# A change to a kernel

A Trainium2 kernel in Tile. Each change is traced through the code before it is run; then its result is given, and at the end why.

## The inputs

From the reference program:

~~~python
D_MODEL = 1024
BATCH = 1
SEQ = 1024
DEPTH = 2
N_MIXERS = 4
N_PER_MIXER = tuple((DEPTH - m + N_MIXERS - 1) // N_MIXERS for m in range(N_MIXERS))
PLE_DIM = 256
ROPE_THETA = 10000.0
EPS = 1e-6
Q_BLOCK = 128
D_FF = (-((-8 * D_MODEL) // 3) + 255) // 256 * 256
GLA_HEADS = 4
GLA_DK = D_MODEL // 2
GLA_DV = D_MODEL
GLA_HK = GLA_DK // GLA_HEADS
GLA_HV = GLA_DV // GLA_HEADS
GLA_RANK = 16
GLA_TAU = 16.0
GLA_CHUNK = 64
GLA_IN = 2 * GLA_DK + 2 * GLA_DV + 2 * GLA_RANK
DIFF_HEAD_DIM = 64
DIFF_HEADS = D_MODEL // (2 * DIFF_HEAD_DIM)
DIFF_IN = 3 * D_MODEL
SSD_D_INNER = 2 * D_MODEL
SSD_HEAD_DIM = 64
SSD_HEADS = SSD_D_INNER // SSD_HEAD_DIM
SSD_GROUPS = 8
SSD_STATE = 128
SSD_CONV = 5
SSD_CHUNK = 128
SSD_CONV_DIM = SSD_D_INNER + 2 * SSD_GROUPS * SSD_STATE
SSD_IN = SSD_D_INNER + SSD_CONV_DIM + 2 * SSD_HEADS
DIL_PAIRS = ((128, 1), (512, 4), (2048, 16))
DIL_GROUPS = len(DIL_PAIRS)
DIL_HEADS = 16
DIL_HEAD_DIM = 64
DIL_IN = 3 * DIL_GROUPS * DIL_WIDTH
~~~

The reference program's inputs, by name, type and shape:

~~~text
x: float32 [1, 1024, 1024]
p: float32 [2, 1, 1024, 256]
norm_mix: float32 [2, 1024]
norm_ffn: float32 [2, 1024]
ffn_w_in: float32 [2, 1024, 5632]
ffn_w_out: float32 [2, 2816, 1024]
ple_norm: float32 [2, 1024]
ple_w_gate: float32 [2, 1024, 1024]
ple_w_proj: float32 [2, 256, 1024]
gla_w_in: float32 [1, 1024, 3104]
gla_w_gate_f: float32 [1, 16, 512]
gla_b_gate_f: float32 [1, 512]
gla_w_gate_b: float32 [1, 16, 512]
gla_b_gate_b: float32 [1, 512]
gla_g_out: float32 [1, 256]
gla_w_out: float32 [1, 1024, 1024]
diff_w_in: float32 [1, 1024, 3072]
diff_g_q: float32 [1, 2, 64]
diff_g_k: float32 [1, 2, 64]
diff_lam_q1: float32 [1, 64]
diff_lam_k1: float32 [1, 64]
diff_lam_q2: float32 [1, 64]
diff_lam_k2: float32 [1, 64]
diff_g_sub: float32 [1, 128]
diff_w_out: float32 [1, 1024, 1024]
ssd_w_in: float32 [0, 1024, 6208]
ssd_conv_w: float32 [0, 5, 4096]
ssd_conv_b: float32 [0, 4096]
ssd_dt_bias_f: float32 [0, 32]
ssd_a_log_f: float32 [0, 32]
ssd_dt_bias_b: float32 [0, 32]
ssd_a_log_b: float32 [0, 32]
ssd_d: float32 [0, 32]
ssd_g_norm: float32 [0, 2048]
ssd_w_out: float32 [0, 2048, 1024]
dil_w_in: float32 [0, 1024, 9216]
dil_g_q: float32 [0, 3, 64]
dil_g_k: float32 [0, 3, 64]
dil_w_out: float32 [0, 1024, 1024]
~~~

## The kernel

This version passes the check below.

~~~python
import itertools
import math
from contextlib import ExitStack
import concourse.bass as bass
import concourse.tile as tile
from concourse import mybir
from concourse._compat import with_exitstack
F32 = mybir.dt.float32
F32R = mybir.dt.float32r
U32 = mybir.dt.uint32
AF = mybir.ActivationFunctionType
ALU = mybir.AluOpType
AX = mybir.AxisListType
PSUM = bass.MemoryType.PSUM
DRAM = bass.MemoryType.DRAM
P = 128
S = 1024
D = 1024
KT = D // P
NT = S // P
DFF = 2816
NJ = DFF // P
NG = NJ // 2
EPS = 1e-6
GH = 4
GDV = 256
CH = 64
NC = S // CH
TAU = 16.0
Q_SCALE = 128 ** -0.5
PACE = 3.1
DH = 8
LAMBDA_INIT = 0.8 - 0.6 * math.exp(-0.3)
ATT_SCALE = 64 ** -0.5
ALL = slice(None)
def f32(ap):
    return ap.bitcast(F32)
def sl(i, n=P):
    return slice(i * n, (i + 1) * n)
def both(pair, *idx):
    return pair[0][idx], pair[1][idx]
@with_exitstack
def kernel_body(
    ctx: ExitStack,
    tc: tile.TileContext,
    x, p, norm_mix, norm_ffn, ffn_w_in, ffn_w_out, ple_norm, ple_w_gate, ple_w_proj,
    gla_w_in, gla_w_gate_f, gla_b_gate_f, gla_w_gate_b, gla_b_gate_b, gla_g_out, gla_w_out,
    diff_w_in, diff_g_q, diff_g_k, diff_lam_q1, diff_lam_k1, diff_lam_q2, diff_lam_k2,
    diff_g_sub, diff_w_out,
    c_ident, c_mask, c_rope,
    out,
    dbg=None,
):
    nc = tc.nc
    x = x[0]
    out = out[0]
    const = ctx.enter_context(tc.tile_pool(name="const", bufs=1))
    praw = ctx.enter_context(tc.tile_pool(name="praw", bufs=4))
    pw = ctx.enter_context(tc.tile_pool(name="pw", bufs=6))
    ph = ctx.enter_context(tc.tile_pool(name="ph", bufs=8))
    tiny = ctx.enter_context(tc.tile_pool(name="tiny", bufs=4))
    psA = ctx.enter_context(tc.tile_pool(name="psA", bufs=2, space=PSUM))
    psB = ctx.enter_context(tc.tile_pool(name="psB", bufs=4, space=PSUM))
    dram = ctx.enter_context(tc.tile_pool(name="dram", bufs=1, space=DRAM))
    ident = const.tile([P, P], F32, name="ident")
    nc.sync.dma_start(ident, c_ident)
    identr = const.tile([P, P], F32R, name="identr")
    nc.vector.tensor_copy(identr, ident)
    mhalf = const.tile([P, 8], F32, name="mhalf")
    nc.vector.memset(mhalf, -0.5)
    def ptA(name):
        return psA.tile([P, 2, 512], F32, tag="A", name=name)
    def ptB(name):
        return psB.tile([P, 512], F32, tag="B", name=name)
    def ht(name, shape=None):
        return ph.tile([P] + (shape or [D]), F32, tag="h", name=name)
    def rawt(name, shape=None):
        return praw.tile([P] + (shape or [D]), F32, tag="raw", name=name)
    def open_pool(name, side="left"):
        return tc.alloc_tile_pool(name=name, bufs=1, side=side, reuse_waits="tile")
    def hi_lo(src, hi, lo, lo_eng=None):
        nc.scalar.copy(hi, src)
        (lo_eng or nc.vector).tensor_tensor(lo, src, f32(hi), ALU.subtract)
    def load_w(fill, shape, name, pool=None, tag="w", bufs=6, lo_eng=None):
        raw = rawt(name + "_raw", shape)
        for dst, src in fill(raw):
            nc.sync.dma_start(dst, src)
        hi = (pool or pw).tile([P] + shape, F32R, tag=tag, name=name + "_hi", bufs=bufs)
        lo = (pool or pw).tile([P] + shape, F32R, tag=tag, name=name + "_lo", bufs=bufs)
        hi_lo(raw, hi, lo, lo_eng or nc.gpsimd)
        return hi, lo
    def w_cols(w, k0, nk, c0, ncol):
        return w[k0 * P:(k0 + nk) * P, c0:c0 + ncol].rearrange("(k p) f -> p k f", p=P)
    def load_cols(w, k0, nk, c0, ncol, name):
        return load_w(lambda r: [(r, w_cols(w, k0, nk, c0, ncol))], [nk, ncol], name)
    def mm3(ps, lhs, rhs, start, stop):
        (lh, ll), (rh, rl) = lhs, rhs
        nc.tensor.matmul(ps, lh, rl, start=start, stop=False)
        nc.tensor.matmul(ps, ll, rh, start=False, stop=False)
        nc.tensor.matmul(ps, lh, rh, start=False, stop=stop)
    def rstd_of(ss, n, scale, name):
        r = tiny.tile([P, n], F32, tag=f"rstd{n}", name=name)
        nc.gpsimd.tensor_scalar(r, ss, scale, EPS, ALU.mult, ALU.add)
        nc.gpsimd.tensor_tensor(r, r, mhalf[:, :n], op=ALU.pow)
        return r
    def load_g(row, name):
        g = const.tile([P, D], F32, tag="grow", name=name)
        nc.sync.dma_start(g, row.partition_broadcast(P))
        return g
    def transpose_t(xn, hi, lo, name):
        for j in range(2):
            ps = ptB(f"{name}_tp{j}").rearrange("p (k t) -> p k t", t=P)
            for i in range(4):
                nc.tensor.transpose(ps[:, i, :], xn[:, sl(j * 4 + i)], ident)
            hi_lo(ps, hi[:, sl(j, 4), :], lo[:, sl(j, 4), :])
    def norm_t(h, g, hilo, name):
        xn = rawt(name + "_xn")
        ss = tiny.tile([P, 1], F32, tag="ss", name=name + "_ss")
        nc.scalar.activation(xn, h, AF.Square, accum_out=ss)
        r = rstd_of(ss, 1, 1.0 / D, name + "_r")
        nc.vector.scalar_tensor_tensor(xn, h, r, g, ALU.mult, ALU.mult)
        transpose_t(xn, hilo[0], hilo[1], name)
    def half_tiles(pool, half, name):
        return tuple(pool.tile([P, KT, 512], F32R, tag=f"x{half}{i}", name=f"{name}{half}{i}") for i in range(2))
    def hx_t(hx, t):
        return both(hx[t // 4], ALL, ALL, sl(t % 4))
    def hx_kt(hx, k, t):
        return both(hx[t // 4], ALL, k, sl(t % 4))
    def hx_k(hx, k, half):
        return both(hx[half], ALL, k)
    def dump(i, h):
        if dbg is not None:
            for t in range(NT):
                nc.sync.dma_start(dbg[i, sl(t), :], h[t])
    def gla(hx, hx_pool, norm_half):
        w_in, w_out = gla_w_in[0], gla_w_out[0]
        pool = open_pool("gla")
        mf = pool.tile([P, P], F32, name="mf")
        nc.sync.dma_start(mf, c_mask)
        reset = pool.tile([P, 512], F32, name="reset")
        nc.vector.memset(reset, 1.0)
        nc.vector.memset(reset.rearrange("p (c i) -> p c i", i=P)[:, :, 0:1], 0.0)
        scores = pool.tile([P, NT, P], F32, name="scores")
        ob = pool.tile([P, NT, GDV], F32, name="ob")
        wg = pool.tile([64, 512], F32, name="wg")
        nc.gpsimd.memset(wg, 0.0)
        nc.sync.dma_start(wg[0:16, :], gla_w_gate_f[0])
        nc.sync.dma_start(wg[32:48, :], gla_w_gate_b[0])
        bg = const.tile([P, 2, GH], F32, name="bg")
        nc.sync.dma_start(bg[:, 0, :], gla_b_gate_f[0].rearrange("(h p) -> p h", p=P))
        nc.sync.dma_start(bg[:, 1, :], gla_b_gate_b[0].rearrange("(h p) -> p h", p=P))
        gout = pool.tile([P, GDV], F32, name="gout")
        nc.sync.dma_start(gout, gla_g_out[0].partition_broadcast(P))
        rs = const.tile([P, GH, NT], F32, name="rs")
        o_dram = dram.tile([S, D], F32, name="o_dram")
        r_dram = dram.tile([S, D], F32, name="r_dram")
        zT = pool.tile([64, S], F32, name="zT")
        zraw = rawt("wz_raw", [KT, 64])
        nc.vector.memset(zraw, 0.0)
        for i in range(2):
            nc.sync.dma_start(zraw[:, :, 32 * i:32 * i + 16], w_cols(w_in, 0, KT, 3072 + 16 * i, 16))
        wz = tuple(pw.tile([P, KT, 64], F32R, tag="w", name=f"wz{i}") for i in range(2))
        hi_lo(zraw, wz[0], wz[1], nc.gpsimd)
        for half in range(2):
            norm_half(half)
            ps = ptB(f"z{half}")
            for k in range(KT):
                mm3(ps[:64, :], both(wz, ALL, k), hx_k(hx, k, half), k == 0, k == KT - 1)
            nc.scalar.copy(zT[:, sl(half, 512)], ps[:64, :])
        qT, kT, vt, gate = {}, {}, {}, {}
        class W:
            def __init__(self, c0, ncol, name):
                self.c0, self.ncol, self.name = c0, ncol, name
                self.nk = 1024 // ncol
                self.raw, self.pair = {}, {}
            def load(self):
                for i in range(KT // self.nk):
                    self.raw[i] = rawt(f"{self.name}_raw{i}", [self.nk, self.ncol])
                    nc.sync.dma_start(self.raw[i], w_cols(w_in, i * self.nk, self.nk, self.c0, self.ncol))
            def split(self, i):
                pair = tuple(pw.tile([P, self.nk, self.ncol], F32R, tag="w", name=f"{self.name}_{i}{j}") for j in range(2))
                raw = self.raw.pop(i)
                nc.scalar.copy(pair[0], raw)
                for c in (sl(0, self.nk // 2), sl(1, self.nk // 2)):
                    nc.gpsimd.tensor_tensor(pair[1][:, c], raw[:, c], f32(pair[0][:, c]), ALU.subtract)
                self.pair[i] = pair
            def parts(self):
                return range(KT // self.nk)
            def at(self, k):
                return both(self.pair[k // self.nk], ALL, k % self.nk)
        def trans_proj(w, dst, key, nm):
            t = ht(nm + "T", [2, 512])
            dst[key] = t.rearrange("p a b -> p (a b)")
            ps = ptA(nm + "ps")
            for half in range(2):
                for k in range(KT):
                    mm3(ps[:, half, :], w.at(k), hx_k(hx, k, half), k == 0, k == KT - 1)
                    yield 0.65
            nc.scalar.copy(t, ps)
        def tok_proj(w, emit, nm):
            for g in range(NT - 2, -1, -2):
                ps = ptA(nm + f"ps{g}").rearrange("p a (b f) -> p (a b) f", f=GDV)
                for i in (1, 0):
                    for k in range(KT):
                        mm3(ps[:, i, :], hx_kt(hx, k, g + i), w.at(k), k == 0, k == KT - 1)
                        if k % 2:
                            yield 0.65
                emit(g, ps[:, 0:2, :])
        def v_out(h):
            def emit(t, ps):
                v = pool.tile([P, 2, GDV], F32, tag="v", name=f"v{h}_{t}", bufs=7)
                nc.scalar.copy(v, ps)
                vt[h, t], vt[h, t + 1] = v[:, 0, :], v[:, 1, :]
            return emit
        def r_out(h):
            def emit(t, ps):
                r = pool.tile([P, 2, GDV], F32, tag="r", name=f"r{h}_{t}", bufs=2)
                nc.scalar.copy(r, ps)
                nc.sync.dma_start(r_dram[t * P:(t + 2) * P, sl(h, GDV)].rearrange("(b p) f -> p b f", p=P), r)
            return emit
        def jobs(names):
            offs = {"q": (0, P), "k": (512, P), "v": (1024, GDV), "r": (2048, GDV)}
            ws = [W(offs[n][0] + h * offs[n][1], offs[n][1], f"w{n}{h}") for n, h in names]
            ws[0].load()
            for i in ws[0].parts():
                ws[0].split(i)
            for j, (n, h) in enumerate(names):
                w = ws[j]
                nxt = ws[j + 1] if j + 1 < len(ws) else None
                if n in "qk":
                    gen = trans_proj(w, qT if n == "q" else kT, h, f"{n}{h}")
                else:
                    gen = tok_proj(w, (v_out if n == "v" else r_out)(h), f"{n}{h}")
                todo = []
                if nxt:
                    nxt.load()
                    todo = list(nxt.parts())
                    free = 6 - 2 * len(list(w.parts()))
                    early, todo = todo[:free // 2], todo[free // 2:]
                else:
                    early = []
                total = 32 if n in "vr" else 16
                for c, cost in enumerate(gen):
                    if early and c >= 2:
                        nxt.split(early.pop(0))
                    yield cost
                for i in early + todo:
                    nxt.split(i)
        def gates(h, d):
            B = ht(f"B{h}_{d}")
            bias = bg[:, d, h:h + 1]
            r32 = slice(32 * d, 32 * d + 32)
            tmps = []
            for half in range(2):
                ps = ptB(f"gps{h}{d}{half}")
                nc.tensor.matmul(ps, wg[r32, sl(h)], zT[r32, sl(half, 512)], start=True, stop=True)
                tmp = rawt(f"gt{h}{d}{half}", [2, 512])
                tmps.append(tmp)
                nc.scalar.activation(tmp[:, 0, :], ps, AF.Abs, bias=bias)
                nc.vector.tensor_scalar(tmp[:, 1, :], ps, bias, 0.0, ALU.add, ALU.min)
                nc.scalar.activation(tmp[:, 0, :], tmp[:, 0, :], AF.Exp, scale=-1.0)
                yield
            for tmp in tmps:
                nc.scalar.activation(tmp[:, 0, :], tmp[:, 0, :], AF.Ln, bias=1.0)
            yield
            for tmp in tmps:
                nc.gpsimd.tensor_tensor(tmp[:, 1, :], tmp[:, 1, :], tmp[:, 0, :], ALU.subtract)
            yield
            for half, tmp in enumerate(tmps):
                la = tmp[:, 1, :]
                Bh = B[:, sl(half, 512)]
                if d == 0:
                    nc.vector.tensor_tensor_scan(Bh, reset, la, 0.0, ALU.mult, ALU.add)
                else:
                    nc.vector.tensor_tensor_scan(Bh[:, ::-1], reset, la[:, ::-1], 0.0, ALU.mult, ALU.add)
            yield
            Bt = B.rearrange("p (t i) -> p t i", i=P)
            one = lambda i: Bt[:, :, i:i + 1].rearrange("p t i -> p (t i)")
            mid, end = one(CH - 1 + d), one(P - 1 if d == 0 else 0)
            m = pool.tile([P, 3, NT], F32, tag="mid", name=f"mid{h}_{d}", bufs=4)
            nc.gpsimd.tensor_scalar(m[:, 0, :], mid, 1.0 / TAU, None, ALU.mult)
            nc.gpsimd.tensor_scalar(m[:, 1, :], mid, -1.0 / TAU, None, ALU.mult)
            nc.gpsimd.tensor_tensor(m[:, 2, :], end, mid, ALU.subtract)
            a, nxt = (slice(0, NT - 1), slice(1, NT))[::1 - 2 * d]
            nc.gpsimd.tensor_tensor(m[:, 2, a], m[:, 2, a], mid[:, nxt], ALU.add)
            yield
            nc.scalar.activation(m[:, 2, :], m[:, 2, :], AF.Exp, scale=1.0 / TAU)
            gate[h, d] = (B, m)
        st = {}
        cur = {}
        def prep(h, d, t):
            B, m = gate[h, d]
            nm = f"{h}_{d}_{t}"
            ts = sl(t)
            ex = pool.tile([P, 2, P], F32, tag="ex", name="ex" + nm, bufs=2)
            nc.scalar.activation(ex[:, 0, :], B[:, ts], AF.Exp, scale=1.0 / TAU, bias=m[:, 1, t:t + 1])
            nc.scalar.activation(ex[:, 1, :], B[:, ts], AF.Exp, scale=-1.0 / TAU, bias=m[:, 0, t:t + 1])
            nc.vector.scalar_tensor_tensor(ex[:, 0, :], qT[h][:, ts], Q_SCALE, ex[:, 0, :], ALU.mult, ALU.mult)
            nc.vector.tensor_tensor(ex[:, 1, :], kT[h][:, ts], ex[:, 1, :], ALU.mult)
            qk = tuple(pool.tile([P, 2, P], F32R, tag=f"qk{i}", name=f"qk{i}{nm}", bufs=3) for i in range(2))
            hi_lo(ex, qk[0], qk[1])
            vv = tuple(pool.tile([P, GDV], F32R, tag=f"vv{i}", name=f"vv{i}{nm}", bufs=2) for i in range(2))
            st["x", h, d, t] = (ex, qk, vv)
        def score(h, d, t):
            ex, qk, vv = st["x", h, d, t]
            nm = f"{h}_{d}_{t}"
            ps = ptB("kups" + nm)
            nc.tensor.transpose(ps[:, :P], ex[:, 1, :], ident)
            ku = tuple(pool.tile([P, P], F32R, tag=f"ku{i}", name=f"ku{i}{nm}", bufs=2) for i in range(2))
            sp = ptB("sps" + nm)
            mm3(sp[:, :P], both(qk, ALL, 1), both(qk, ALL, 0), True, True)
            hi_lo(ps[:, :P], ku[0], ku[1])
            hi_lo(vt[h, t], vv[0], vv[1])
            st["k", h, d, t] = ku
            if d == 1:
                nc.scalar.copy(scores[:, t, :], sp[:, :P])
            else:
                nc.vector.copy_predicated(scores[:, t, :], mf.bitcast(U32), sp[:, :P])
                pT = tuple(pool.tile([P, P], F32R, tag=f"p{i}", name=f"p{i}{nm}", bufs=2) for i in range(2))
                hi_lo(scores[:, t, :], pT[0], pT[1])
                st["p", h, d, t] = pT
        def update(h, d, t, last):
            ex, qk, vv = st["x", h, d, t]
            ku = st.pop(("k", h, d, t))
            nm = f"{h}_{d}_{t}"
            st["s", h, d, t] = cur.get((h, d))
            if last:
                return
            alpha = gate[h, d][1][:, 2, t:t + 1]
            ups = ptB("ups" + nm)
            mm3(ups[:, :GDV], ku, vv, True, True)
            w = pool.tile([P, GDV], F32, tag="wst", name="wst" + nm, bufs=2)
            if (h, d) in cur:
                pw_, pal, _ = cur[h, d]
                nc.vector.scalar_tensor_tensor(w, pw_, pal, ups[:, :GDV], ALU.mult, ALU.add)
            else:
                nc.vector.tensor_copy(w, ups[:, :GDV])
            s2 = tuple(pool.tile([P, GDV], F32R, tag=f"s{i}", name=f"s{i}{nm}", bufs=2) for i in range(2))
            nc.scalar.activation(s2[0], w, AF.Copy, scale=alpha)
            nc.vector.scalar_tensor_tensor(s2[1], w, alpha, f32(s2[0]), ALU.mult, ALU.subtract)
            cur[h, d] = (w, alpha, s2)
        def output(h, d, t):
            ex, qk, vv = st.pop(("x", h, d, t))
            state = st.pop(("s", h, d, t))
            nm = f"{h}_{d}_{t}"
            if d == 1 and state is None:
                return
            ops = ptB("ops" + nm)[:, :GDV]
            if d == 0:
                mm3(ops, st.pop(("p", h, d, t)), vv, True, state is None)
            if state is not None:
                mm3(ops, both(qk, ALL, 0), state[2], d == 1, True)
            if d == 1:
                nc.scalar.copy(ob[:, t, :], ops)
                return
            o = pool.tile([P, GDV], F32, tag="o", name="o" + nm, bufs=2)
            if t == NT - 1:
                nc.vector.tensor_copy(o, ops)
            else:
                nc.vector.tensor_tensor(o, ob[:, t, :], ops, ALU.add)
            nc.scalar.activation(ops, o, AF.Square, accum_out=rs[:, h, t:t + 1])
            nc.gpsimd.tensor_tensor(o, o, gout, ALU.mult)
            nc.sync.dma_start(o_dram[sl(t), sl(h, GDV)], o)
        def run(gen):
            for _ in gen:
                pass
        run(gates(0, 1))
        run(gates(0, 0))
        run(jobs([("q", 0), ("k", 0), ("v", 0)]))
        steps = [(h, d, t) for h in range(GH) for d in (1, 0)
                 for t in (range(NT) if d == 0 else range(NT - 1, -1, -1))]
        filler = jobs([("q", 1), ("k", 1), ("v", 1), ("r", 0), ("q", 2), ("k", 2), ("v", 2),
                       ("q", 3), ("k", 3), ("v", 3), ("r", 1), ("r", 2)])
        due = 0.0
        def pump(amount):
            nonlocal due
            due += amount
            while due > 0:
                c = next(filler, None)
                if c is None:
                    return
                due -= c
        E = mybir.EngineType
        with tc.manual_schedule(engines={E.PE, E.DVE, E.Activation, E.Pool}):
            prep(*steps[0])
            gg = None
            for i in range(len(steps) + 1):
                now = steps[i] if i < len(steps) else None
                was = steps[i - 1] if i else None
                if i + 1 < len(steps):
                    prep(*steps[i + 1])
                if now:
                    if i % 16 == 1 and now[0] + 1 < GH:
                        gg = itertools.chain(gates(now[0] + 1, 1), gates(now[0] + 1, 0))
                    score(*now)
                pump(PACE * 0.4)
                if was:
                    update(*was, last=(i - 1) % 16 in (7, 15))
                if gg is not None and i % 16 >= 1:
                    next(gg, None)
                    if i % 16 == 14:
                        run(gg)
                pump(PACE * 0.3)
                if was:
                    h = was[0]
                    output(*was)
                    if i % 16 == 0:
                        nc.gpsimd.tensor_scalar(rs[:, h, :], rs[:, h, :], 1.0 / GDV, EPS, ALU.mult, ALU.add)
                        nc.gpsimd.tensor_tensor(rs[:, h, :], rs[:, h, :], mhalf, op=ALU.pow)
                pump(PACE * 0.3)
            run(filler)
        run(jobs([("r", 3)]))
        pool.release()
        hx_pool.release()
        pool = open_pool("glao")
        wo = [load_w(lambda r, k=k: [(r, w_out[sl(k), :])], [D], f"gwo{k}", pool, f"wo{k}", 2,
                     nc.vector if k % 2 else nc.gpsimd) for k in range(KT)]
        hs, gated = [], {}
        for t in range(NT):
            h = ht(f"h{t}")
            nc.sync.dma_start(h, x[sl(t), :])
            hs.append(h)
        def gate_t(t):
            o, r = rawt(f"go{t}o", [GH, GDV]), rawt(f"go{t}r", [GH, GDV])
            nc.sync.dma_start(o.rearrange("p a b -> p (a b)"), o_dram[sl(t), :])
            nc.sync.dma_start(r.rearrange("p a b -> p (a b)"), r_dram[sl(t), :])
            nc.scalar.activation(r, r, AF.Silu)
            for h in range(GH):
                nc.vector.scalar_tensor_tensor(o[:, h, :], o[:, h, :], rs[:, h, t:t + 1], r[:, h, :], ALU.mult, ALU.mult)
            return o.rearrange("p a b -> p (a b)")
        return hs, out_tiles(hs, wo, gate_t, "go"), pool
    def out_tiles(hs, wo, source, nm):
        src, pair = {}, {}
        for i in range(NT + 2):
            if i < NT:
                src[i] = source(i)
            if 1 <= i <= NT:
                pair[i - 1] = tuple(pw.tile([P, KT, P], F32R, tag="w", name=f"{nm}t{i}{j}") for j in range(2))
                transpose_t(src.pop(i - 1), pair[i - 1][0], pair[i - 1][1], f"{nm}t{i - 1}")
            if i >= 2:
                t = i - 2
                ps = ptA(f"{nm}{t}")
                for n in range(2):
                    for k in range(KT):
                        mm3(ps[:, n, :], both(pair[t], ALL, k), both(wo[k], ALL, sl(n, 512)), k == 0, k == KT - 1)
                h2 = hs[t].rearrange("p (a b) -> p a b", b=512)
                nc.vector.tensor_tensor(h2, h2, ps, ALU.add)
                yield t
    def ffn(layer, hs, hx, hx_pool):
        w_in, w_out = ffn_w_in[layer], ffn_w_out[layer]
        left = open_pool(f"ffn{layer}")
        acts, wos = {}, {}
        def in_proj(j):
            nm = f"f{layer}_{j}"
            ws = [load_cols(w_in, 0, KT, c + j * P, P, f"{nm}w{i}") for i, c in enumerate((0, DFF))]
            pair = tuple(left.tile([P, S], F32R, tag="act", name=f"{nm}a{i}", bufs=6) for i in range(2))
            wos[j] = load_w(lambda r: [(r, w_out[sl(j), :])], [D], nm + "o", left, "wo", 4)
            sil = left.tile([P, 2, 512], F32, tag="sil", name=nm + "sil", bufs=2)
            pss = []
            for w in ws:
                ps = ptA(nm + "ps")
                for half in range(2):
                    for k in range(KT):
                        mm3(ps[:, half, :], both(w, ALL, k), hx_k(hx, k, half), k == 0, k == KT - 1)
                pss.append(ps)
            for half in range(2):
                nc.scalar.activation(sil[:, half, :], pss[0][:, half, :], AF.Silu)
                nc.vector.tensor_tensor(sil[:, half, :], sil[:, half, :], pss[1][:, half, :], ALU.mult)
                hi_lo(sil[:, half, :], pair[0][:, sl(half, 512)], pair[1][:, sl(half, 512)])
            acts[j] = pair
        def out_tile(g, t):
            for n in range(2):
                ps = ptB(f"f{layer}o{g}_{t}_{n}")
                cs = sl(n, 512)
                for i, j in enumerate((2 * g, 2 * g + 1)):
                    mm3(ps, both(acts[j], ALL, sl(t)), both(wos[j], ALL, cs), i == 0, i == 1)
                nc.vector.tensor_tensor(hs[t][:, cs], hs[t][:, cs], ps, ALU.add)
        for j in range(NJ):
            in_proj(j)
            if j >= 2 and j % 2 == 0:
                for t in range(NT):
                    out_tile(j // 2 - 1, t)
        hx_pool.release()
        def tiles():
            for t in range(NT):
                out_tile(NG - 1, t)
                yield t
        return tiles(), left
    def ple_weights(layer):
        right = open_pool(f"plew{layer}", "right")
        wgt = [load_w(lambda r, k=k: [(r, ple_w_gate[layer][sl(k), :])], [D], f"pg{layer}{k}", right, f"pg{k}", 2)
               for k in range(KT)]
        wpr = [load_w(lambda r, k=k: [(r, ple_w_proj[layer][sl(k), :])], [D], f"pp{layer}{k}") for k in range(2)]
        return right, wgt, wpr
    def ple_norm_t(layer, h, g, t, scr):
        nm = f"pn{layer}{t}"
        pair = tuple(scr.tile([P, KT, P], F32R, tag=f"pn{i}", name=f"{nm}{i}", bufs=2) for i in range(2))
        norm_t(h, g, pair, nm)
        pt = scr.tile([P, 256], F32, tag="pt", name=nm + "pt", bufs=2)
        nc.sync.dma_start(pt, p[layer, 0][sl(t), :])
        ps = ptB(nm + "pps")
        for i in range(2):
            nc.tensor.transpose(ps[:, sl(i)], pt[:, sl(i)], ident)
        pp = tuple(scr.tile([P, 256], F32R, tag=f"pp{i}", name=f"{nm}pp{i}", bufs=2) for i in range(2))
        hi_lo(ps[:, 0:256], pp[0], pp[1])
        return pair, pp
    def ple_t(layer, h, t, normed, wgt, wpr, scr):
        nm = f"pl{layer}{t}"
        pair, pp = normed
        sig = scr.tile([P, 2, 512], F32, tag="sig", name=nm + "sig")
        ps = ptA(nm + "g")
        for n in range(2):
            for k in range(KT):
                mm3(ps[:, n, :], both(pair, ALL, k), both(wgt[k], ALL, sl(n, 512)), k == 0, k == KT - 1)
            nc.scalar.activation(sig[:, n, :], ps[:, n, :], AF.Sigmoid)
        for n in range(2):
            pps = ptB(f"{nm}p{n}")
            for k in range(2):
                mm3(pps, both(pp, ALL, sl(k)), both(wpr[k], ALL, sl(n, 512)), k == 0, k == 1)
            nc.vector.tensor_tensor(sig[:, n, :], sig[:, n, :], pps, ALU.mult)
            nc.vector.tensor_tensor(h[:, sl(n, 512)], h[:, sl(n, 512)], sig[:, n, :], ALU.add)
    def diff(hx, close_hx, h_dram):
        w_in, w_out = diff_w_in[0], diff_w_out[0]
        pool = open_pool("diff")
        o_dram = dram.tile([S, D], F32, name="od_dram")
        gd = const.tile([P, D], F32, tag="grow", name="gd")
        gqk, gsub = gd[:, 0:256], gd[:, 256:384]
        nc.sync.dma_start(gqk[:, 0:128], diff_g_q[0].rearrange("a b -> (a b)").partition_broadcast(P))
        nc.sync.dma_start(gqk[:, 128:256], diff_g_k[0].rearrange("a b -> (a b)").partition_broadcast(P))
        nc.vector.tensor_scalar(gqk[:, 0:128], gqk[:, 0:128], ATT_SCALE, None, ALU.mult)
        nc.sync.dma_start(gsub, diff_g_sub[0].partition_broadcast(P))
        nc.vector.tensor_scalar(gsub, gsub, 1.0 - LAMBDA_INIT, None, ALU.mult)
        lam = rawt("lam", [6, 64])
        for i, a in enumerate((diff_lam_q1, diff_lam_q2, diff_lam_k1, diff_lam_k2)):
            nc.sync.dma_start(lam[:, i, :], a[0].partition_broadcast(P))
        nc.vector.tensor_tensor(lam[:, 4:6, :], lam[:, 0:2, :], lam[:, 2:4, :], ALU.mult)
        ls = const.tile([P, 2], F32, name="ls")
        nc.vector.tensor_reduce(ls, lam[:, 4:6, :], AX.X, ALU.add)
        nc.scalar.activation(ls, ls, AF.Exp)
        neglam = const.tile([P, 1], F32, name="neglam")
        nc.vector.tensor_tensor(neglam, ls[:, 1:2], ls[:, 0:1], ALU.subtract)
        nc.vector.tensor_scalar(neglam, neglam, -LAMBDA_INIT, None, ALU.add)
        N = DH * NT
        wq, wv, kst, qs, vs, st = {}, {}, {}, {}, {}, {}
        raws = {}
        v_dram = dram.tile([S, D], F32, name="v_dram")
        g4 = lambda z: z.rearrange("p (g d) -> p g d", d=64)
        sw = lambda z: z.rearrange("p (g s d) -> p g s d", s=2, d=32)
        def v_load(b, i):
            if b < 4:
                raws["v", b, i] = r = rawt(f"dwv{b}{i}_raw", [4, 256])
                nc.sync.dma_start(r, w_cols(w_in, 4 * i, 4, 2 * D + b * 256, 256))
        def v_split(b, i):
            if b >= 4:
                return
            raw = raws.pop(("v", b, i))
            wv[b, i] = tuple(ht(f"dwv{b}{i}{j}", [4, 256]) for j in range(2))
            hi, lo = (w.bitcast(F32R) for w in wv[b, i])
            nc.scalar.copy(hi, raw)
            nc.gpsimd.tensor_tensor(lo, raw, f32(hi), ALU.subtract)
        def values():
            for b in range(4):
                for half in range(2):
                    ps = ptA(f"dv{b}{half}").rearrange("p a (b f) -> p (a b) f", f=256)
                    for i in range(4):
                        for k in range(KT):
                            w = tuple(w.bitcast(F32R)[:, k % 4] for w in wv[b, k // 4])
                            mm3(ps[:, i, :], hx_kt(hx, k, 4 * half + i), w, k == 0, k == KT - 1)
                        if half == 0 and i == 0:
                            v_load(b + 1, 0)
                        if i == 2:
                            v_split(b + 1, half)
                            if half == 0:
                                v_load(b + 1, 1)
                        if i < 3:
                            yield
                    v = pw.tile([P, 4, 256], F32, tag="w", name=f"dvo{b}{half}")
                    nc.scalar.copy(v, ps)
                    nc.sync.dma_start(v_dram[half * 512:(half + 1) * 512, sl(b, 256)]
                                      .rearrange("(k p) f -> p k f", p=P), v)
                    yield
        def load_v(h):
            if h < DH:
                raws["h", h] = r = rawt(f"dv{h}_raw", [NT, P])
                nc.sync.dma_start(r, v_dram[:, sl(h)].rearrange("(k p) f -> p k f", p=P))
        def split_v(h):
            if h < DH:
                raw = raws.pop(("h", h))
                vs[h] = tuple(pw.tile([P, NT, P], F32R, tag="w", name=f"dv{h}{j}") for j in range(2))
                hi_lo(raw, vs[h][0], vs[h][1], nc.gpsimd)
        def load_raw(hh, i):
            if hh < DH:
                raws[hh, i] = r = rawt(f"dqk{hh}{i}_raw", [4, 256])
                nc.sync.dma_start(r[:, :, 0:P], w_cols(w_in, 4 * i, 4, hh * P, P))
                nc.sync.dma_start(r[:, :, P:256], w_cols(w_in, 4 * i, 4, D + hh * P, P))
        def split_hi(hh, i):
            if hh < DH:
                src, tag = (ph, "h") if hh % 2 else (pw, "w")
                pair = tuple(src.tile([P, 4, 256], F32R, tag=tag, name=f"dw{hh}{i}{j}") for j in range(2))
                wq[hh, i] = pair
                nc.scalar.copy(pair[0], raws[hh, i])
        def split_lo(hh, i, eng, part=None):
            if hh < DH:
                pair, raw = wq[hh, i], raws[hh, i]
                c = ALL if part is None else sl(part, 2)
                eng.tensor_tensor(pair[1][:, c], raw[:, c], f32(pair[0][:, c]), ALU.subtract)
        def att_s(i):
            h, t = divmod(i, NT)
            pss = []
            for c in range(2):
                ps = ptA(f"da{h}_{t}s{c}")
                for n in range(2):
                    for s in range(2):
                        nc.tensor.matmul(ps[:, n, :], qs[i][:, c, :], kst[h][:, 2 * c + s, sl(n, 512)],
                                         start=s == 0, stop=s == 1)
                pss.append(ps)
            mx = tiny.tile([P, 2], F32, tag="mx", name=f"da{i}mx")
            l = tiny.tile([P, 2], F32, tag="l", name=f"da{i}l")
            st["s", i] = (pss, mx, l, [])
        def att_max(i):
            pss, mx, l, es = st["s", i]
            for c in range(2):
                nc.vector.tensor_reduce(mx[:, c:c + 1], pss[c], AX.XY, ALU.max, negate=True)
        def att_exp(i, c):
            pss, mx, l, es = st["s", i]
            e = ph.tile([P, 2, 512], F32, tag="h", name=f"da{i}e{c}")
            nc.scalar.activation(e, pss[c], AF.Exp, bias=mx[:, c:c + 1], accum_out=l[:, c:c + 1])
            es.append(e)
        def att_coef(i):
            pss, mx, l, es = st["s", i]
            r = tiny.tile([P, 2], F32, tag="rl", name=f"da{i}r", bufs=6)
            nc.vector.reciprocal(r, l)
            cf = tiny.tile([P, 1], F32, tag="cf", name=f"da{i}cf")
            nc.vector.scalar_tensor_tensor(cf, l[:, 0:1], neglam, r[:, 1:2], ALU.mult, ALU.mult)
            st["c", i] = (r, cf)
        def att_d(i):
            es = st.pop(("s", i))[3]
            r, cf = st.pop(("c", i))
            nc.vector.scalar_tensor_tensor(es[0], es[1], cf, es[0], ALU.mult, ALU.add)
            st["d", i] = es[0].rearrange("p a b -> p (a b)")
            st["l", i] = r
        def att_t(i):
            e = st.pop(("d", i))
            pss = []
            for j in range(2):
                ps = ptB(f"da{i // NT}_{i % NT}_tp{j}").rearrange("p (k t) -> p k t", t=P)
                for k in range(4):
                    nc.tensor.transpose(ps[:, k, :], e[:, sl(j * 4 + k)], ident)
                pss.append(ps)
            if i % 2 == 0:
                st["dt"] = tuple(pool.tile([P, KT, 2, P], F32R, tag=f"dt{j}", name=f"da{i}dt{j}") for j in range(2))
            st["t", i] = (pss, st["dt"])
        def att_hi(i, j):
            pss, dt = st["t", i]
            nc.scalar.copy(dt[0][:, sl(j, 4), i % 2, :], pss[j])
        def att_lo(i, j):
            pss, dt = st["t", i]
            nc.vector.tensor_tensor(dt[1][:, sl(j, 4), i % 2, :], pss[j], f32(dt[0][:, sl(j, 4), i % 2, :]), ALU.subtract)
        def att_v(i):
            h = i // NT
            st.pop(("t", i - 1))
            dt = st.pop(("t", i))[1]
            av = ptB(f"da{h}_{i % NT}av")
            for k in range(KT):
                mm3(av[:, 0:256], both(vs[h], ALL, k), tuple(z[:, k].rearrange("p a t -> p (a t)") for z in dt),
                    k == 0, k == KT - 1)
            st["v", i] = av
        def att_oc(i):
            oT = pool.tile([P, 256], F32, tag="oT", name=f"da{i}oT")
            nc.scalar.copy(oT, st.pop(("v", i))[:, 0:256])
            st["oT", i] = oT
        def att_ot(i):
            oT = st.pop(("oT", i))
            ps = ptB(f"da{i // NT}_{i % NT}_ob").rearrange("p (a t) -> p a t", t=P)
            for j in range(2):
                nc.tensor.transpose(ps[:, j, :], oT[:, sl(j)], ident)
            ss = tiny.tile([P, 2], F32, tag="ss2", name=f"da{i}ss")
            for j in range(2):
                nc.scalar.activation(ps[:, 2 + j, :], ps[:, j, :], AF.Square, scale=st["l", i - 1 + j][:, 0:1],
                                     accum_out=ss[:, j:j + 1])
            rr = rstd_of(ss, 2, 1.0 / P, f"da{i}rr")
            for j in range(2):
                nc.gpsimd.tensor_tensor(rr[:, j:j + 1], rr[:, j:j + 1], st.pop(("l", i - 1 + j))[:, 0:1], ALU.mult)
            st["o", i] = (ps, rr)
        def att_out(i):
            h, t = divmod(i, NT)
            ps, rr = st.pop(("o", i))
            o = pool.tile([P, 2, P], F32, tag="o", name=f"da{i}o", bufs=1)
            for j in range(2):
                nc.vector.scalar_tensor_tensor(o[:, j, :], ps[:, j, :], rr[:, j:j + 1], gsub, ALU.mult, ALU.mult)
            nc.sync.dma_start(o_dram[(t - 1) * P:(t + 1) * P, sl(h)].rearrange("(j p) f -> p j f", p=P), o)
        def pr_mm(u):
            h, t = divmod(u, NT)
            ps = ptB(f"dp{h}_{t}")
            for k in range(KT):
                mm3(ps[:, 0:256], hx_kt(hx, k, t), both(wq[h, k // 4], ALL, k % 4), k == 0, k == KT - 1)
            tmp = rawt(f"dp{u}tmp", [4, 256])
            rope = pool.tile([P, 2, 64], F32, tag="rope", name=f"rope{u}", bufs=2)
            nc.sync.dma_start(rope, c_rope[t])
            st["p", u] = (ps, tmp, rope)
        def pr_sq(u):
            ps, tmp, rope = st["p", u]
            nc.scalar.activation(tmp[:, 0, :], ps[:, 0:256], AF.Square)
        def pr_r(u):
            ps, tmp, rope = st["p", u]
            ss = tiny.tile([P, 4], F32, tag="ss4", name=f"dp{u}ss")
            nc.vector.tensor_reduce(ss, g4(tmp[:, 0, :]), AX.X, ALU.add)
            st["r", u] = rstd_of(ss, 4, 1.0 / 64, f"dp{u}r")
        def pr_n(u):
            ps, tmp, rope = st["p", u]
            r = st.pop(("r", u))
            nc.vector.tensor_tensor(g4(tmp[:, 1, :]), g4(ps[:, 0:256]), r.unsqueeze(2).broadcast_to([P, 4, 64]), ALU.mult)
        def pr_rope(u):
            ps, tmp, rope = st["p", u]
            qk, a, b = tmp[:, 1, :], tmp[:, 2, :], tmp[:, 3, :]
            nc.gpsimd.tensor_tensor(qk, qk, gqk, ALU.mult)
            nc.gpsimd.tensor_tensor(g4(a), g4(qk), rope[:, 0:1, :].broadcast_to([P, 4, 64]), ALU.mult)
            for s in range(2):
                nc.gpsimd.tensor_tensor(sw(b)[:, :, s, :], sw(qk)[:, :, 1 - s, :],
                                        rope[:, 1:2, sl(s, 32)].broadcast_to([P, 4, 32]), ALU.mult)
            nc.gpsimd.tensor_tensor(a, a, b, ALU.add)
        def pr_hl(u):
            a = st.pop(("p", u))[1][:, 2, :]
            hl = pool.tile([P, 640], F32R, tag="hl", name=f"hl{u}", bufs=2)
            qq = hl[:, 0:256].rearrange("p (c d) -> p c d", d=128)
            kk = hl[:, 256:640].rearrange("p (c d) -> p c d", d=192)
            nc.scalar.copy(qq[:, :, 0:64], g4(a)[:, 0:2, :])
            nc.scalar.copy(kk[:, :, 0:64], g4(a)[:, 2:4, :])
            nc.gpsimd.tensor_tensor(qq[:, :, 64:128], g4(a)[:, 0:2, :], f32(qq[:, :, 0:64]), ALU.subtract)
            nc.gpsimd.tensor_tensor(kk[:, :, 64:128], g4(a)[:, 2:4, :], f32(kk[:, :, 0:64]), ALU.subtract)
            nc.scalar.copy(kk[:, :, 128:192], g4(a)[:, 2:4, :])
            st["hl", u] = (qq, kk)
        def pr_t(u):
            h, t = divmod(u, NT)
            qq, kk = st.pop(("hl", u))
            if t == 0:
                kst[h] = pool.tile([P, 4, S], F32R, tag="kst", name=f"kst{h}", bufs=2)
            tp = ptB(f"dp{h}_{t}tk").bitcast(F32R).rearrange("p (c t) -> p c t", t=P)
            for c in range(2):
                for s in range(2):
                    nc.tensor.transpose(tp[:, 2 * c + s, :], kk[:, c, s * 64:s * 64 + P], identr)
            nc.scalar.copy(kst[h][:, :, sl(t)], f32(tp))
            tp = ptB(f"dp{h}_{t}tq").bitcast(F32R).rearrange("p (c t) -> p c t", t=P)
            for c in range(2):
                nc.tensor.transpose(tp[:, c, :], qq[:, c, :], identr)
            qs[u] = pool.tile([P, 2, P], F32R, tag="q", name=f"dq{u}", bufs=9)
            nc.scalar.copy(qs[u], f32(tp[:, 0:2, :]))
        def step(i):
            cur, pa = (0 <= j < N for j in (i, i - 1))
            av = pa and i % 2 == 0
            ov = 0 <= i - 2 < N and i % 2 == 1
            u, pu, pt = i + 10, i + 9, i + 8
            has_u, has_pu, has_pt = (0 <= j < N for j in (u, pu, pt))
            hh, ut = divmod(u, NT)
            if has_u and ut == 2:
                load_raw(hh + 1, 0)
            if has_u and ut == 4:
                load_raw(hh + 1, 1)
            if i >= -1 and i % NT == NT - 1:
                load_v((i + 1) // NT)
            if cur:
                att_s(i)
            if ov:
                att_oc(i - 2)
            if cur:
                att_max(i)
            if pa:
                att_t(i - 1)
                att_hi(i - 1, 0)
            if cur:
                att_exp(i, 0)
            if has_pu:
                pr_hl(pu)
            if pa:
                att_lo(i - 1, 0)
                att_hi(i - 1, 1)
            if cur:
                att_exp(i, 1)
            if pa:
                att_lo(i - 1, 1)
            if has_u:
                pr_mm(u)
            if ov:
                att_ot(i - 2)
            if cur:
                att_coef(i)
            if has_u:
                pr_sq(u)
                pr_r(u)
            if cur:
                att_d(i)
            if has_u:
                pr_n(u)
                pr_rope(u)
            if has_pt:
                pr_t(pt)
            if ov:
                att_out(i - 2)
            if av:
                att_v(i - 1)
            if i >= 0 and i % NT == 0:
                split_v(i // NT)
            if has_u and ut == 5:
                split_hi(hh + 1, 0)
                split_lo(hh + 1, 0, nc.gpsimd, 0)
            if has_u and ut == 6:
                split_lo(hh + 1, 0, nc.gpsimd, 1)
                split_hi(hh + 1, 1)
                split_lo(hh + 1, 1, nc.vector, 0)
            if has_u and ut == 7:
                split_lo(hh + 1, 1, nc.vector, 1)
        for j in range(2):
            v_load(0, j)
            v_split(0, j)
        for j in range(2):
            load_raw(0, j)
        E = mybir.EngineType
        with tc.manual_schedule(engines={E.PE, E.DVE, E.Activation, E.Pool}):
            gen = values()
            for j in range(2):
                next(gen)
                split_hi(0, j)
                split_lo(0, j, nc.vector)
            for i in range(-10, 0):
                step(i)
                for j in range(3):
                    next(gen, None)
            for _ in gen:
                pass
            for i in range(0, N + 2):
                step(i)
        close_hx[1]()
        pool.release()
        close_hx[0]()
        pool = open_pool("diffo")
        wo = [load_w(lambda r, k=k: [(r, w_out[sl(k), :])], [D], f"dwo{k}", pool, f"wo{k}", 2,
                     nc.vector if k % 2 else nc.gpsimd) for k in range(KT)]
        hs = []
        for t in range(NT):
            h = ht(f"h2_{t}")
            nc.sync.dma_start(h, h_dram[sl(t), :])
            hs.append(h)
        def load_o(t):
            o = rawt(f"do{t}")
            nc.sync.dma_start(o, o_dram[sl(t), :])
            return o
        return hs, out_tiles(hs, wo, load_o, "do"), pool
    hx_pool = open_pool("hxg", "right")
    hx = [half_tiles(hx_pool, i, "hxg") for i in range(2)]
    g = load_g(norm_mix[0], "gm0")
    xs = []
    for t in range(NT):
        xt = ht(f"x{t}")
        nc.sync.dma_start(xt, x[sl(t), :])
        xs.append(xt)
    def norm_half(half):
        for t in range(4 * half, 4 * half + 4):
            norm_t(xs[t], g, hx_t(hx, t), f"nx{t}")
    hs, tiles, left = gla(hx, hx_pool, norm_half)
    h_dram = dram.tile([S, D], F32, name="h_dram")
    for layer in range(2):
        hx_pool = open_pool(f"hxf{layer}", "right")
        hx = [half_tiles(hx_pool, i, f"hxf{layer}") for i in range(2)]
        g = load_g(norm_ffn[layer], f"gf{layer}")
        for t in tiles:
            norm_t(hs[t], g, hx_t(hx, t), f"nf{layer}{t}")
        dump(3 * layer, hs)
        left.release()
        tiles, left = ffn(layer, hs, hx, hx_pool)
        g = load_g(ple_norm[layer], f"gp{layer}")
        wright, wgt, wpr = ple_weights(layer)
        for t in tiles:
            pass
        dump(3 * layer + 1, hs)
        left.release()
        if layer == 0:
            hx0_pool = open_pool("hxd0")
            hx0 = half_tiles(hx0_pool, 0, "hxd")
        scr = open_pool(f"ple{layer}")
        if layer == 0:
            g2 = scr.tile([P, D], F32, name="g2")
            nc.sync.dma_start(g2, norm_mix[1].partition_broadcast(P))
        normed = {}
        for t in range(NT + 1):
            if t < NT:
                normed[t] = ple_norm_t(layer, hs[t], g, t, scr)
            if t >= 1:
                u = t - 1
                ple_t(layer, hs[u], u, normed[u], wgt, wpr, scr)
                dst = h_dram if layer == 0 else out
                nc.sync.dma_start(dst[sl(u), :], hs[u])
                if layer == 0 and u < 4:
                    norm_t(hs[u], g2, both(hx0, ALL, ALL, sl(u)), f"nd{u}")
        dump(3 * layer + 2, hs)
        wright.release()
        if layer == 1:
            scr.release()
        else:
            hx1_pool = open_pool("hxd1", "right")
            hx1 = half_tiles(hx1_pool, 1, "hxd")
            for u in range(4, NT):
                norm_t(hs[u], g2, both(hx1, ALL, ALL, sl(u - 4)), f"nd{u}")
            scr.release()
            hs, tiles, left = diff([hx0, hx1], (hx0_pool.release, hx1_pool.release), h_dram)
_INS = ['x', 'p', 'norm_mix', 'norm_ffn', 'ffn_w_in', 'ffn_w_out', 'ple_norm', 'ple_w_gate', 'ple_w_proj',
        'gla_w_in', 'gla_w_gate_f', 'gla_b_gate_f', 'gla_w_gate_b', 'gla_b_gate_b', 'gla_g_out', 'gla_w_out',
        'diff_w_in', 'diff_g_q', 'diff_g_k', 'diff_lam_q1', 'diff_lam_k1', 'diff_lam_q2', 'diff_lam_k2',
        'diff_g_sub', 'diff_w_out']
_OUTS = [((1, 1024, 1024), 'float32')]
def _constants():
    import numpy as np
    i = np.arange(P)
    fwd = i[:, None] <= i[None, :]
    inv = np.float32(10000.0) ** (-np.arange(32, dtype=np.float32) * np.float32(2.0) / np.float32(64))
    ang = np.arange(S, dtype=np.float32)[:, None] * inv[None, :]
    cos, sin = np.cos(ang), np.sin(ang)
    rope = np.stack([np.concatenate([cos, cos], 1), np.concatenate([-sin, sin], 1)], 1)
    rope = rope.reshape(NT, P, 2, 64)
    return {
        'c_ident': np.eye(P, dtype=np.float32),
        'c_mask': fwd.astype(np.float32),
        'c_rope': np.ascontiguousarray(rope, dtype=np.float32),
    }
def kernel(**inputs):
    import numpy as _np
    import concourse.bacc as _bacc
    import concourse.tile as _tile
    from concourse import mybir as _mybir
    from concourse.bass_utils import run_bass_kernel_spmd as _run
    nc = _bacc.Bacc("TRN2", target_bir_lowering=False, num_devices=1)
    arrays, args = {}, []
    given = {name: _np.ascontiguousarray(inputs[name]) for name in _INS}
    given.update(_constants())
    for name, a in given.items():
        arrays[f"in_{name}_dram"] = a
        args.append(nc.dram_tensor(f"in_{name}_dram", a.shape, _mybir.dt.from_np(a.dtype), kind="ExternalInput").ap())
    for i, (shape, dtype) in enumerate(_OUTS):
        dt = _mybir.dt.from_np(_np.dtype(dtype))
        args.append(nc.dram_tensor(f"out_{i}_dram", shape, dt, kind="ExternalOutput").ap())
    with _tile.TileContext(nc) as tc:
        kernel_body(tc, *args)
    r = _run(nc, [arrays], core_ids=[0])
    return r.results[0]["out_0_dram"]
~~~

## The check

Each version is built for the chip and then run in the instruction-level simulator with its race detector on. The run must end, and the outputs must be finite and agree with the reference within bounds. A version can fail by a data race, a semaphore race, a deadlock, NaN or inf, wrong values, a read of memory that it has not written, or a refusal by the build. The simulator fills memory that was never written with NaN and refuses most reads of bytes that still belong to an earlier tile. Tile gives a tile its slot at its first write; tiles of one tag take their slots in the order in which the code first writes them, while other ready work may be reordered; a deadlock over slots is found when the kernel is built. The race detector takes semaphore waits and drains, with what follows from them, as order. Queue order serves between TensorE's matmuls and transposes, except in the row-tile case below; on another engine it does not order a compute instruction's write after an earlier compute instruction's read, whatever the distance. It also counts as data races, when nothing orders them, two engines on one PSUM bank and 32-partition quadrant, reads included; two matmuls from different row tiles of one tiling mode into one bank and quadrant; and two Pool instructions in which different Q7 cores both read or both write the same 16 partitions, the cores being counted from each operand's start partition. A wait on an engine's compute instruction covers its earlier compute instructions. Most reads of SBUF or PSUM bytes last written under another tensor's name are refused, padding included.

## Change 1, to the kernel above

~~~diff
--- before.py
+++ after.py
@@ -617,10 +617,9 @@
             mx = tiny.tile([P, 2], F32, tag="mx", name=f"da{i}mx")
             l = tiny.tile([P, 2], F32, tag="l", name=f"da{i}l")
             st["s", i] = (pss, mx, l, [])
-        def att_max(i):
+        def att_max(i, c):
             pss, mx, l, es = st["s", i]
-            for c in range(2):
-                nc.vector.tensor_reduce(mx[:, c:c + 1], pss[c], AX.XY, ALU.max, negate=True)
+            nc.vector.tensor_reduce(mx[:, c:c + 1], pss[c], AX.XY, ALU.max, negate=True)
         def att_exp(i, c):
             pss, mx, l, es = st["s", i]
             e = ph.tile([P, 2, 512], F32, tag="h", name=f"da{i}e{c}")
@@ -694,24 +693,30 @@
             ps = ptB(f"dp{h}_{t}")
             for k in range(KT):
                 mm3(ps[:, 0:256], hx_kt(hx, k, t), both(wq[h, k // 4], ALL, k % 4), k == 0, k == KT - 1)
-            tmp = rawt(f"dp{u}tmp", [4, 256])
             rope = pool.tile([P, 2, 64], F32, tag="rope", name=f"rope{u}", bufs=2)
             nc.sync.dma_start(rope, c_rope[t])
-            st["p", u] = (ps, tmp, rope)
+            st["ps", u] = (ps, rope)
         def pr_sq(u):
-            ps, tmp, rope = st["p", u]
+            ps, rope = st.pop(("ps", u))
+            if u % 2 == 0:
+                tmp = rawt(f"dp{u}tmp", [4, 256])
+            elif u < NT:
+                tmp = pw.tile([P, 4, 256], F32, tag="w", name=f"dp{u}tmp")
+            else:
+                tmp = ht(f"dp{u}tmp", [4, 256])
+            nc.scalar.copy(tmp[:, 1, :], ps[:, 0:256])
             nc.scalar.activation(tmp[:, 0, :], ps[:, 0:256], AF.Square)
+            st["p", u] = (tmp, rope)
         def pr_r(u):
-            ps, tmp, rope = st["p", u]
             ss = tiny.tile([P, 4], F32, tag="ss4", name=f"dp{u}ss")
-            nc.vector.tensor_reduce(ss, g4(tmp[:, 0, :]), AX.X, ALU.add)
+            nc.vector.tensor_reduce(ss, g4(st["p", u][0][:, 0, :]), AX.X, ALU.add)
             st["r", u] = rstd_of(ss, 4, 1.0 / 64, f"dp{u}r")
         def pr_n(u):
-            ps, tmp, rope = st["p", u]
+            tmp = st["p", u][0]
             r = st.pop(("r", u))
-            nc.vector.tensor_tensor(g4(tmp[:, 1, :]), g4(ps[:, 0:256]), r.unsqueeze(2).broadcast_to([P, 4, 64]), ALU.mult)
+            nc.vector.tensor_tensor(g4(tmp[:, 1, :]), g4(tmp[:, 1, :]), r.unsqueeze(2).broadcast_to([P, 4, 64]), ALU.mult)
         def pr_rope(u):
-            ps, tmp, rope = st["p", u]
+            tmp, rope = st["p", u]
             qk, a, b = tmp[:, 1, :], tmp[:, 2, :], tmp[:, 3, :]
             nc.gpsimd.tensor_tensor(qk, qk, gqk, ALU.mult)
             nc.gpsimd.tensor_tensor(g4(a), g4(qk), rope[:, 0:1, :].broadcast_to([P, 4, 64]), ALU.mult)
@@ -720,7 +725,7 @@
                                         rope[:, 1:2, sl(s, 32)].broadcast_to([P, 4, 32]), ALU.mult)
             nc.gpsimd.tensor_tensor(a, a, b, ALU.add)
         def pr_hl(u):
-            a = st.pop(("p", u))[1][:, 2, :]
+            a = st.pop(("p", u))[0][:, 2, :]
             hl = pool.tile([P, 640], F32R, tag="hl", name=f"hl{u}", bufs=2)
             qq = hl[:, 0:256].rearrange("p (c d) -> p c d", d=128)
             kk = hl[:, 256:640].rearrange("p (c d) -> p c d", d=192)
@@ -749,6 +754,7 @@
             cur, pa = (0 <= j < N for j in (i, i - 1))
             av = pa and i % 2 == 0
             ov = 0 <= i - 2 < N and i % 2 == 1
+            out_ = 0 <= i - 3 < N and i % 2 == 0
             u, pu, pt = i + 10, i + 9, i + 8
             has_u, has_pu, has_pt = (0 <= j < N for j in (u, pu, pt))
             hh, ut = divmod(u, NT)
@@ -758,52 +764,54 @@
                 load_raw(hh + 1, 1)
             if i >= -1 and i % NT == NT - 1:
                 load_v((i + 1) // NT)
-            if cur:
-                att_s(i)
             if ov:
                 att_oc(i - 2)
             if cur:
-                att_max(i)
+                att_s(i)
             if pa:
                 att_t(i - 1)
+            if cur:
+                att_max(i, 0)
+            if has_pu:
+                pr_n(pu)
+                pr_rope(pu)
+            if cur:
+                att_max(i, 1)
+            if pa:
                 att_hi(i - 1, 0)
             if cur:
                 att_exp(i, 0)
-            if has_pu:
-                pr_hl(pu)
             if pa:
-                att_lo(i - 1, 0)
                 att_hi(i - 1, 1)
             if cur:
                 att_exp(i, 1)
             if pa:
+                att_lo(i - 1, 0)
                 att_lo(i - 1, 1)
+            if out_:
+                att_out(i - 3)
             if has_u:
                 pr_mm(u)
+            if cur:
+                att_coef(i)
+                att_d(i)
+            if has_pu:
+                pr_hl(pu)
             if ov:
                 att_ot(i - 2)
-            if cur:
-                att_coef(i)
             if has_u:
                 pr_sq(u)
                 pr_r(u)
-            if cur:
-                att_d(i)
-            if has_u:
-                pr_n(u)
-                pr_rope(u)
             if has_pt:
                 pr_t(pt)
-            if ov:
-                att_out(i - 2)
             if av:
                 att_v(i - 1)
             if i >= 0 and i % NT == 0:
                 split_v(i // NT)
-            if has_u and ut == 5:
+            if has_u and ut == (5 if hh else 7):
                 split_hi(hh + 1, 0)
                 split_lo(hh + 1, 0, nc.gpsimd, 0)
-            if has_u and ut == 6:
+            if has_u and ut == (6 if hh else 7):
                 split_lo(hh + 1, 0, nc.gpsimd, 1)
                 split_hi(hh + 1, 1)
                 split_lo(hh + 1, 1, nc.vector, 0)
@@ -823,11 +831,11 @@
                 split_lo(0, j, nc.vector)
             for i in range(-10, 0):
                 step(i)
-                for j in range(3):
+                for j in range(4 if i < -6 else 3):
                     next(gen, None)
             for _ in gen:
                 pass
-            for i in range(0, N + 2):
+            for i in range(0, N + 3):
                 step(i)
         close_hx[1]()
         pool.release()
~~~

### Trace

**Step 1. The diff in order.**
- `att_max(i, c)` reduces one of the two psA tiles per call into column c of `mx`.
- `pr_mm` no longer creates `tmp` and stores `(ps, rope)` under `"ps"`.
- `pr_sq` picks `tmp` from tag raw (u even), w (u odd, below 8) or h (u odd, from 8). It copies `ps` to `tmp[:, 1]`, then squares `ps` into `tmp[:, 0]`.
- `pr_r`, `pr_n`, `pr_rope` and `pr_hl` unpack the new tuple. `pr_n` works in place on `tmp[:, 1]`.
- `step` gets `out_`. `pr_n`/`pr_rope` move to the next step (`pu`), `pr_hl` moves after `pr_mm`, and `att_out` moves one step later. `att_oc` goes before `att_s`, and `att_coef`/`att_d` go before `att_ot`.
- The `wq[1]` splits move from u = 5 and 6 to u = 7.
- The prologue pulls 4 units of `values()` for i < -6, else 3. The main loop ends at i = N+2 = 66.

**Step 2. Dictionary keys and names.** `"ps", u` is set in `pr_mm(u)` and popped in `pr_sq(u)` of the same step. `"p", u` and `"r", u` are set there, and `pr_n`, `pr_rope`, `pr_hl` use them at i+1, where pu = u. At i = -10, pu = -1 and the guard is false. At i = 54, pu = 63 still runs, and `pr_t(63)` runs at i = 55. `pr_hl` pops `[0][:, 2, :]`, which is `tmp[:, 2]`, written by Pool in `pr_rope` just before. All four rows of `tmp` have a writer before their first read.

**Step 3. Tail of attention.** `att_v(63)` is at i = 64, and `att_oc(63)`/`att_ot(63)` are at i = 65. `out_` at i = 66 gives `att_out(63)`, which `range(0, N + 3)` reaches. First trip: ot(1) at i = 3, out(1) at i = 4; i = 2 gives -1, guarded. No output rows are dropped.

**Step 4. Units of `values()`.** There are 8 yields per b, 32 in all. Nexts done before step(i): -10: 2, -9: 6, -8: 10, -7: 14, -6: 18, -5: 21, -4: 24, -3: 27, -2: 30, -1: 33. Block b finishes at yield 8(b+1), so all of `values()` is issued before step(-1), where `load_v(0)` reads `v_dram`.

**Step 5. Does h deadlock in the prologue?** It has 8 slots, and the engines are in code order. `v_split(2,·)` comes before yields 11 and 15, with `wv[0]` done at 8. `v_split(3,·)` comes before 19 and 23, with `wv[1]` done at 16. At step(-3), 27 nexts have passed, so `wv[2]` is done and only `wv[3]` holds 4. `wq[1]` takes 4, making 8. `tmp8` is raw. `tmp9`, at step(-1), needs an h slot, and `wv[3]`'s last matmul was issued before yield 32. Its release precedes it on PE, so no cycle forms.

**Step 6. h in steady state.** An odd `wq` holds 4. In step i, `es[0]` of i-1 is released by `att_t(i-1)`, which PE now issues before `att_exp(i, 0)`. The two new exps make 6, and an odd `tmp(i+9)` makes 7. Counting the old `es[0]` as well gives 8. `es[1]` dies in `att_d(i)` before `pr_sq(u)`. `wq[1]` is read last at u = 15, while `wq[3]` is split at u = 21 and 22, so they never overlap.

**Step 7. The w tag, 6 slots.** `wq[0]` holds 4 until u = 7, leaving 2 for `dvo` and odd `tmp`. `tmp1` lives from step -9 to step -8's `pr_hl`, and one `dvo` falls between (yield 8). `tmp3` sees yield 16, `tmp5` yield 24, `tmp7` yield 28: one each. An older `dvo` frees through its store. `wq[2]` is split at i = 3 and 4 beside `vs[0]`: 6. `vs[1]` comes at the end of step 8, after `att_v(7)` in that step.

**Step 8. The raw tag, 4 slots.** The weights for head 1 now wait longer: loaded at i = -8 and -6, split at -3. The peak is after step(-6): `v(3,0)`, two weight raws and `tmp4`, exactly 4. The unit before yield 19 splits `v(3,0)` and then loads `v(3,1)`, again 4; `tmp4` dies in step(-5). `tmp6` makes 3 with the weights, since `v(3,1)` is split before yield 23. Would a fifth appear with `load_v(0)` at -1? By then the weights are gone. Later peaks are 3, for example `load_v` raw, one weight raw and an even `tmp`.

**Step 9. Splits at u = 7.** With hh = 0, all three conditions hold at ut = 7: hi 0, lo 0 part 0, lo 0 part 1, hi 1, lo 1 part 0, lo 1 part 1. Every half is written before `pr_mm(8)` at step(-2). For hh ≥ 1 the old 5/6/7 pattern remains.

**Step 10. psB, 4 slots.** In an odd step, `av` is copied by `att_oc` first; then come tp0, tp1, dp, ob, tk, tq. ob needs at most the fourth slot with tp0, tp1 and dp live. tk needs tp0 back, whose hi and lo precede on ACT and DVE. In an even step, ob survives beside tp0 and tp1, `att_out` on DVE frees it before `pr_mm`, and dp is freed by `pr_sq`. Each wait points to an earlier instruction. psA turns over through max and exp as before.

**Step 11. Small rings.** `rl` has 6: at `att_ot`, r of i-3 to i is live, 4. `rstd2` and `rstd4` hold a value for one step, with 4 slots. `rope(u)` is loaded after `pr_rope(u-1)` in code: at most 2. `hl` holds i+9 and i+8: 2. `q` holds 9, and `att_s(i)` reads `qs[i]` before `pr_t(i+8)` ends. `dt` is created at odd i, after `att_v` at i-1. `oT` is written and transposed in one step.

**Step 12. Engine rules and order.** The new copy is ScalarE PSUM to SBUF in fp32, which is legal. `pr_n` now has SBUF inputs starting at partition 0, so the different-quadrant hazard in the Trainium skill's VectorE page does not arise. Its input and output elements coincide. `ps` has only ScalarE readers, one after another; the write by PE and the reuse are tile dependencies. Pool operands all start at partition 0.

**Step 13. Values and crossing waits.** Copying before scaling gives the same product. DVE runs max 0, `pr_n(pu)`, max 1. `pr_n` needs only the previous step's Pool rstd, which needs only the previous DVE reduce. Pool's rope waits on `pr_n`, and ACT's `hl` copies wait on Pool. None waits on a later instruction of its own queue. `att_out` needs rr, issued one step before.

**Step 14. Weighing.** No fault was found. The riskiest new access is odd `tmp` in tag h at step(-1), closed by the 33 units already pulled through `range(4 if i < -6 else 3)` together with the split at u = 7. The full raw ring around step(-6) is next, closed by the split before its load. The forecast is that this version will pass.

Verdict before the run: it passes the check (chance of passing: 86 in 100).

### Result

The version passed the check.

## Why change 1 passed

A near version deadlocked:

~~~text
DeadlockException: Deadlock detected!
Tile gf1_20281 (needed by I-20282, InstDMACopy from kernel.py::108) is waiting for a slot of tag 'grow' of pool 'const' (bufs=1); all of that tag's slots are held by gd_11664.
Tile rope7_12739 (needed by I-12740, InstDMACopy from kernel.py::697) is waiting for a slot of tag 'rope' of pool 'diff' (bufs=2); all of that tag's slots are held by rope5_12456, rope6_12599.
Tile dwv301_12536 (needed by I-12538, InstTensorTensor from kernel.py::560) is waiting for a slot of tag 'h' of pool 'ph' (bufs=8); all of that tag's slots are held by dp5tmp_12464, dw100_12483, dw101_12484, dwv200_12142, dwv201_12143, dwv210_12367, dwv211_12368, dwv300_12535.
[cut]
~~~

From that version to this one:

~~~diff
--- before.py
+++ after.py
@@ -699,5 +699,10 @@
         def pr_sq(u):
             ps, rope = st.pop(("ps", u))
-            tmp = (ht if u % 2 else rawt)(f"dp{u}tmp", [4, 256])
+            if u % 2 == 0:
+                tmp = rawt(f"dp{u}tmp", [4, 256])
+            elif u < NT:
+                tmp = pw.tile([P, 4, 256], F32, tag="w", name=f"dp{u}tmp")
+            else:
+                tmp = ht(f"dp{u}tmp", [4, 256])
             nc.scalar.copy(tmp[:, 1, :], ps[:, 0:256])
             nc.scalar.activation(tmp[:, 0, :], ps[:, 0:256], AF.Square)
@@ -804,8 +809,8 @@
             if i >= 0 and i % NT == 0:
                 split_v(i // NT)
-            if has_u and ut == 5:
+            if has_u and ut == (5 if hh else 7):
                 split_hi(hh + 1, 0)
                 split_lo(hh + 1, 0, nc.gpsimd, 0)
-            if has_u and ut == 6:
+            if has_u and ut == (6 if hh else 7):
                 split_lo(hh + 1, 0, nc.gpsimd, 1)
                 split_hi(hh + 1, 1)
@@ -827,5 +832,5 @@
             for i in range(-10, 0):
                 step(i)
-                for j in range(3):
+                for j in range(4 if i < -6 else 3):
                     next(gen, None)
             for _ in gen:
~~~

The tightest place is tag `h` of pool `ph`, 8 slots, while `values()` still runs. `wv[2]` holds 4 slots until block 2's last matmul, just before yield 24, and `wv[3]` holds 4 until block 3's, before yield 32. Between `v_split(3, 1)` and that matmul the tag is therefore full, with no slot left for an odd `tmp` or `wq[1]`.

The near version had both. Its message lists `dp5tmp`, `dw100`, `dw101`, four `dwv2..` tiles and `dwv300`, while `dwv301` waits on the `nc.gpsimd.tensor_tensor` of `v_split`. What would free a slot (`pr_hl(5)`, the rest of block 2, `pr_mm(15)`) comes later in the manually scheduled order. The waits of `rope7` and `gf1` are likely consequences.

Three edits clear it. `elif u < NT` puts the odd `tmp1` to `tmp7` in tag `w`, where `wq[0]` leaves 2 of 6 slots. `ut == (5 if hh else 7)`, with its pair for 6, delays `wq[1]` to step(-3), when 27 units are out and `wv[2]` is finished. `range(4 if i < -6 else 3)` reaches 27 there and 33 before step(-1), so `wv[3]` is finished before `tmp9` asks for `h`; three units per step would give only 29 (not run).

The rule, one slot per live tile and first writes in code order, comes from the check's text and the message.

The trace in hindsight. The forecast was right. Steps 5, 7 and 9 decided it: `h` counted against 27 and 33 units, the odd `tmp1` to `tmp7` fitted beside `wq[0]`, and the splits moved to u = 7. The unit counts, the raw peak of 4 after step(-6) and the `w` count recount correctly.

Step 13 is false in "`pr_n` needs only the previous step's Pool rstd": it also reads `tmp[:, 1, :]`, written by `nc.scalar.copy` in `pr_sq` of the previous step. That wait also points to an earlier instruction, so the finding stands.

Step 14 ranks `tmp9` at step(-1) first; the near run broke earlier, at `dwv301`. The pass settles the doubts about slots in `h`, `w`, raw and psB for the build; it settles nothing about the chip.

To carry over. When a temporary moves to another pool tag or lives a step longer under a manual schedule, recount that tag's live tiles at each prologue step, interleaved generator units included, and check that every release comes earlier in code order than the request needing it.
